# A change to a kernel

A Trainium2 kernel in raw Bass for eight cores. Each change is traced through the code before it is run; then its result is given, and at the end why.

## The inputs

From the reference program:

~~~python
D_MODEL = 1024
BATCH = 32
SEQ = 2048
DEPTH = 1
EPS = 1e-6
NEG = -1e30
D_FF = 2816
MLA_HEADS = 8
Q_LORA = 256
KV_LORA = 128
QK_NOPE = 64
QK_ROPE = 32
V_HEAD = 64
ROPE_THETA = 10000.0
Q_BLOCK = 128
SWA_HEADS = 8
SWA_KV_HEADS = 2
SWA_HEAD_DIM = 64
WINDOW = 128
REL_BUCKETS = 32
REL_MAX_DIST = 128
MLA_OUT = MLA_HEADS * V_HEAD
SWA_OUT = SWA_HEADS * SWA_HEAD_DIM
D_MIX = MLA_OUT + SWA_OUT
IN_WIDTHS = (Q_LORA, KV_LORA + QK_ROPE, SWA_HEADS * SWA_HEAD_DIM,
             SWA_KV_HEADS * SWA_HEAD_DIM, SWA_KV_HEADS * SWA_HEAD_DIM)
D_IN = sum(IN_WIDTHS)
IN_SPLITS = tuple(int(s) for s in np.cumsum(IN_WIDTHS)[:-1])
kernel_name = "hymba_mla_swa_macaron_t5"
def setup_inputs(seed: int = 0) -> dict:
    key = jax.random.key(seed)
    ks = iter(jax.random.split(key, 32))
    L = DEPTH
    def w(shape, fan_in):
        return jax.random.normal(next(ks), shape, jnp.float32) * fan_in ** -0.5
    def gain(shape):
        return 1.0 + 0.02 * jax.random.normal(next(ks), shape, jnp.float32)
    return {
        "x": jax.random.normal(next(ks), (BATCH, SEQ, D_MODEL), jnp.float32),
        "g_ffn1": gain((L, D_MODEL)),
        "w_ffn1_gate": w((L, D_MODEL, D_FF), D_MODEL),
        "w_ffn1_up": w((L, D_MODEL, D_FF), D_MODEL),
        "w_ffn1_down": w((L, D_FF, D_MODEL), D_FF),
        "g_mix": gain((L, D_MODEL)),
        "w_in": w((L, D_MODEL, D_IN), D_MODEL),
        "g_q_a": gain((L, Q_LORA)),
        "w_q_b": w((L, Q_LORA, MLA_HEADS * (QK_NOPE + QK_ROPE)), Q_LORA),
        "g_kv_a": gain((L, KV_LORA)),
        "w_kv_b": w((L, KV_LORA, MLA_HEADS * (QK_NOPE + V_HEAD)), KV_LORA),
        "attn_sinks": 0.5 * jax.random.normal(next(ks), (L, SWA_HEADS), jnp.float32),
        "rel_bias": 0.5 * jax.random.normal(next(ks), (REL_BUCKETS, SWA_HEADS), jnp.float32),
        "g_out_mla": gain((L, MLA_OUT)),
        "g_out_swa": gain((L, SWA_OUT)),
        "w_o": w((L, D_MIX, D_MODEL), D_MIX),
        "g_ffn2": gain((L, D_MODEL)),
        "w_ffn2_gate": w((L, D_MODEL, D_FF), D_MODEL),
        "w_ffn2_up": w((L, D_MODEL, D_FF), D_MODEL),
        "w_ffn2_down": w((L, D_FF, D_MODEL), D_FF),
        "g_final": gain((D_MODEL,)),
    }
~~~

## The kernel

This version passes the check below. Parts that the changes do not touch are left out, as marked.

~~~python
import contextlib
import math
import numpy as np
import concourse.bass as bass
import concourse.mybir as mybir
from concourse.bass_utils import run_bass_kernel_spmd
F32 = mybir.dt.float32
BF16 = mybir.dt.bfloat16
I32 = mybir.dt.int32
AF = mybir.ActivationFunctionType
ALU = mybir.AluOpType
D = 1024
S = 2048
DFF = 2816
NFC = DFF // 128
T = 512
NTI = S // T
EPS = 1e-6
NEG = -30000.0
SC_MLA = 96.0 ** -0.5
SC_SWA = 0.125
HCH = 12
HALVES = ((0, 12, 0, 0), (12, 10, 1, 0))
QUARTERS = ((0, 6, 0, 0), (6, 6, 0, 6), (12, 5, 1, 0), (17, 5, 1, 5))
NA = 4
NB = 3
NM = 3
NMP = 21
M_COLS = {3: 640, 5: 640, 11: 512}
NHS = 3
FG = 2
MARG = {0: 45.0, 1: 30.0}
MAGIC = 1597463007.0
D_POOL = 1.25
MM = 0.2185
LAT = {"pe": 0.33, "act": 0.22, "dve": 0.18, "pool": 0.3}
SLACK_M = 0.6
SLACK_E = 0.2
LEAD_E = 10.0
DMA_BW = 300e3
DMA_FIX = 2.2
# ... lines 42 to 45 left out
    def __init__(self):
        self.ops = []
        self.last_w = {}
        self.readers = {}
        self.vt = 0.0
        self.m = None
        self.slack = 0.0
# ... lines 53 to 79 left out
    def op(self, eng, reads, writes, fn, dur, vt=None):
        o = Op()
        o.eng, o.reads, o.writes, o.fn, o.dur = eng, tuple(reads), tuple(writes), fn, dur
        o.vt = self.vt if vt is None else vt
        o.m = self.m
        o.kind = "op"
        o.nbytes = 0
        o.slack = self.slack if eng == "pe" else 0.0
        return self._add(o, o.reads, o.writes)
    def dma(self, eng, sem, reads, writes, out, in_, nbytes, vt=None, slack=0.0):
        o = Op()
        sem = sem + "_" + eng
        o.eng, o.reads, o.writes = eng, tuple(reads), tuple(writes)
        o.args = (sem, out, in_)
        o.dur = 0.42 if eng in ("sp", "act") else 0.9
        o.vt = self.vt if vt is None else vt
        o.m = self.m
        o.kind = "dma"
        o.nbytes = nbytes
        o.slack = slack
        return self._add(o, o.reads, o.writes + (("dsem", sem),))
# ... lines 101 to 165 left out
class Tracker:
    def __init__(self, nc, es):
        self.nc = nc
        self.engs = {"pe": nc.tensor, "act": nc.scalar, "dve": nc.vector, "pool": nc.gpsimd, "sp": nc.sync}
        self.sems = {}
        self.cnt = {}
        for e in ("pe", "act", "dve", "pool"):
            self.sems[e] = es.enter_context(nc.semaphore("sem_" + e))
# ... lines 174 to 179 left out
    def dma_sem(self, name):
        if name not in self.dma_sems:
            self.dma_sems[name] = [self.es.enter_context(self.nc.semaphore("dsem_" + name)), 0]
        return self.dma_sems[name]
    def _wait(self, e, tok):
        name, sem, val = tok
        if name == "pe" and e == "pe":
            return
        if self.seen[e].get(name, 0) >= val:
            return
        self.engs[e].wait_ge(sem, val)
        self.seen[e][name] = val
    def _deps(self, e, reads, writes):
        toks = {}
        def add(tok):
            if tok is None:
                return
            if toks.get(tok[0], (None, None, -1))[2] < tok[2]:
                toks[tok[0]] = tok
        for k in reads:
            add(self.last_w.get(k))
        for k in writes:
            add(self.last_w.get(k))
            for t in self.readers.get(k, {}).values():
                add(t)
        for tok in toks.values():
            self._wait(e, tok)
    def _commit(self, tok, reads, writes):
        for k in reads:
            self.readers.setdefault(k, {})[tok[0]] = tok
        for k in writes:
            self.last_w[k] = tok
            self.readers[k] = {}
    def op(self, e, reads, writes, fn):
        self._deps(e, reads, writes)
        inst = fn()
        self.cnt[e] += 1
        inst.then_inc(self.sems[e], 1)
        self._commit((e, self.sems[e], self.cnt[e]), reads, writes)
    def dma(self, q, semname, reads, writes, out, in_):
        self._deps(q, reads, writes)
        s = self.dma_sem(semname)
        if s[1] > 0:
            self._wait(q, ("d_" + semname, s[0], s[1]))
        inst = self.engs[q].dma_start(out=out, in_=in_)
        s[1] += 16
        inst.then_inc(s[0], 16)
        self._commit(("d_" + semname, s[0], s[1]), reads, writes)
def build_program(NSEQ):
    nc = bass.Bass("TRN2", target_bir_lowering=False)
    NT = NSEQ * NTI
    def din(name, shape, dt=F32):
        return nc.dram_tensor(name, list(shape), dt, kind="ExternalInput").ap()
    def dscr(name, shape, dt=BF16):
        return nc.dram_tensor(name, list(shape), dt, kind="Internal").ap()
    xT = din("xT", [NSEQ, D, S])
    outT = nc.dram_tensor("outT", [NSEQ, D, S], F32, kind="ExternalOutput").ap()
# ... lines 237 to 248 left out
    with contextlib.ExitStack() as es:
        es.enter_context(nc.allow_low_precision("bf16 matmul operands, fp32 accumulation"))
        tr = Tracker(nc, es)
        G = Graph()
        base = (nc.sbuf_base + 63) // 64 * 64
        addr = [base]
        def sb(name, shape, dt, at=None):
            per = 4 if dt in (F32, I32) else 2
            for d in shape[1:]:
                per *= d
            off = addr[0] if at is None else at
            t = nc.alloc_sbuf_tensor_at("sb_" + name, list(shape), dt, offset=off)
            if at is None:
                addr[0] = (addr[0] + per + 31) // 32 * 32
            return t
        def here():
            return addr[0]
        h = [sb(f"h{i}", [128, 8, T], F32) for i in range(NHS)]
        aKT = here()
        KT = sb("KT", [128, NTI, 8, T], BF16)
        aVA = here()
        VA = sb("VA", [128, 16, 8, 65], BF16)
        ksz = sb("ksz", [128, 5, 2, 128], BF16)
        VS = sb("VS", [128, 5, 2, 65], BF16)
        aX = here()
        PT = sb("PT", [128, 8, T], BF16)
        um = sb("um", [128, 8, T], BF16, at=aX)
        aY = here()
        QT = sb("QT", [128, 8, T], BF16)
        uo = sb("uo", [128, 8, T], BF16, at=aY)
        QS = sb("QS", [128, 4, T], BF16)
# ... lines 280 to 293 left out
        trM = sb("trM", [128, 256], BF16, at=aW + 2048)
        u1 = sb("u", [128, 8, T], BF16)
        act1 = sb("act", [128, HCH, T], BF16)
        tb = sb("tb", [128, 2, T], F32)
        slotA = [sb(f"slotA{i}", [128, 2048], BF16) for i in range(NA)]
        slotB = [sb(f"slotB{i}", [128, 1536], BF16) for i in range(NB)]
        aF = here()
        acF = sb("acF", [128, T], F32)
        trF = sb("trF", [128, 128], BF16, at=aF)
        slotM = [sb(f"slotM{i}", [128, 1024], BF16) for i in range(NM)]
        Bb = sb("Bb", [128, 2, 8, 128], F32)
        sqF = sb("sqF", [128, 2, T], BF16)
        sqM = sb("sqM", [128, 2, T], BF16)
        sel = sb("sel", [128, 4, 128], BF16)
        gains = sb("gains", [128, 43], F32)
# ... lines 309 to 324 left out
        PS = [es.enter_context(nc.psum_tensor(f"ps{i}", [128, 512], F32)) for i in range(8)]
        def P(b):
            return ("P", b)
        def hk(n, kc):
            return ("h", n % NHS, kc)
        def ktk(ti, hd):
            return [("KT", ti, hd, 0), ("KT", ti, hd, 1)]
        VAALL = [("VA", kb) for kb in range(16)]
        def d_act(n, ap=0):
            return 0.19 + n * 0.000833 + 0.093 * ap
        def d_dve(n, mode=1):
            return 0.16 + n / 960.0 / mode
        first_deps = {}
        def load_x(n, pieces, q, vt, after=()):
            si, ti = divmod(n, NTI)
            w = 8 // pieces
            for i in range(pieces):
                G.dma(q, f"x{n % NHS}_{i}_{pieces}", after, [hk(n, kc) for kc in range(i * w, (i + 1) * w)],
                      h[n % NHS][:, i * w:(i + 1) * w, :],
                      xT[si, i * w * 128:(i + 1) * w * 128, ti * T:(ti + 1) * T].rearrange("(k p) t -> p k t", p=128),
                      w * 128 * T * 4, vt=vt + i * 0.01, slack=15.0 if n >= 2 else 0.0)
        load_x(0, 8, "sp", -5000)
        G.dma("act", "gn", [], [("gains",)], gains[:], gains_in, 22000, vt=-5000)
        G.dma("pool", "c0", [], [("ident",)], ident[:], cst_in[:, 0:128], 65536, vt=-5000)
        G.dma("pool", "c1", [], [("cmin",)], cmin[:], cst_in[:, 128:256], 65536, vt=-4000)
        for i, v in enumerate((1.0 / 1024, 1.0 / 256, 1.0 / 128)):
            G.op("dve", [], [("onesc", i)], lambda i=i, v=v: nc.vector.memset(onesc[:, i:i + 1], v), 0.1, vt=-5000)
# ... lines 352 to 361 left out
        def newton(a, b, w, tag):
            kk = (tag,)
            x, y, t1_, t2_ = b[:, 0, 0:w], b[:, 3, 0:w], b[:, 1, 0:w], b[:, 2, 0:w]
            G.op("dve", [kk], [kk], lambda: nc.vector.tensor_scalar(
                out=t1_.bitcast(I32), in0=x.bitcast(I32), scalar1=1, scalar2=None,
                op0=ALU.logical_shift_right), 0.12)
            G.op("dve", [kk], [kk], lambda: nc.vector.tensor_scalar(
                out=y.bitcast(I32), in0=t1_.bitcast(I32), scalar1=-1.0, scalar2=MAGIC, op0=ALU.mult,
                op1=ALU.add), 0.12)
            for _ in range(3):
                G.op("dve", [kk], [kk], lambda: nc.vector.tensor_tensor(out=t1_, in0=y, in1=y, op=ALU.mult), 0.12)
                G.op("dve", [kk], [kk], lambda: nc.vector.scalar_tensor_tensor(
                    out=t2_, in0=t1_, scalar=-0.5, in1=x, op0=ALU.mult, op1=ALU.mult), 0.12)
                G.op("dve", [kk], [kk], lambda: nc.vector.scalar_tensor_tensor(
                    out=y, in0=t2_, scalar=1.5, in1=y, op0=ALU.add, op1=ALU.mult), 0.12)
        def eps_in(src, skeys, b, w, tag, scale=1.0):
            G.op("dve", skeys, [(tag,)], lambda: nc.vector.tensor_scalar(
                out=b[:, 0, 0:w], in0=src, scalar1=scale, scalar2=EPS, op0=ALU.mult, op1=ALU.add), 0.12)
        def bcast(nw, nwb, tag, ng, bank, trow, tkeys):
            src = nw[:, 3, 0:4 * ng].rearrange("p (g j) -> p g j", j=4)
            G.op("dve", [(tag,)], [(tag + "b",)], lambda: nc.vector.tensor_copy(
                out=nwb[:, 0:ng, 0:4], in_=src), 0.12)
            G.op("dve", [(tag,), (tag + "b",)], [(tag + "b",)], lambda: nc.vector.tensor_tensor(
                out=nwb[:, 0:ng, 4:8], in0=src, in1=nwb[:, 0:ng, 0:4], op=ALU.subtract), 0.12)
            tp = PS[bank][:].bitcast(BF16)
            def tr4():
                inst = None
                for g in range(ng):
                    inst = nc.tensor.transpose(tp[:, g * 128:(g + 1) * 128], nwb[:, g, :], ident[:])
                return inst
            G.op("pe", [(tag + "b",), ("ident",)], [P(bank)], tr4, ng * 0.06)
            G.op("dve", [P(bank)], tkeys, lambda: nc.vector.tensor_copy(
                out=trow[:, 0:ng * 128], in_=tp[:, 0:ng * 128]), 0.2)
        def spread(trow, tkeys, g, bank):
            def mm():
                inst = None
                for j in range(4):
                    inst = nc.tensor.matmul(PS[bank][:, j * 128:(j + 1) * 128], lhsT=sel[:, j, :],
                                            rhs=trow[:, g * 128:(g + 1) * 128], start=(j == 0), stop=True,
                                            skip_group_check=True)
                return inst
            G.op("pe", tkeys + [("sel",)], [P(bank)], mm, 4 * 0.06)
        assert addr[0] <= nc.sbuf_usable_end, (addr[0], nc.sbuf_usable_end)
        G.op("dve", [], [("sel",)], lambda: nc.vector.memset(sel[:], 0.0), 0.3, vt=-4000)
        G.op("dve", [], [("nwFb",)], lambda: nc.vector.memset(nwFb[:], 0.0), 0.1, vt=-4000)
        G.op("dve", [], [("nwMb",)], lambda: nc.vector.memset(nwMb[:], 0.0), 0.2, vt=60)
        G.op("dve", [("ident",), ("sel",)], [("sel",)], lambda: nc.vector.tensor_tensor(
            out=sel[0:32], in0=ident[0:32, 0:4].unsqueeze(2).to_broadcast([32, 4, 128]),
            in1=ident[0:32, 4:8].unsqueeze(2).to_broadcast([32, 4, 128]), op=ALU.add), 0.7, vt=-3000)
        def stat_mm(sq, s, skey, bank, col, first, last, oc=0):
            def mm():
                inst = None
                for j in range(4):
                    inst = nc.tensor.matmul(PS[bank][:, col + j:col + j + 1], lhsT=sq[:, s, j * 128:(j + 1) * 128],
                                            rhs=onesc[:, oc:oc + 1], start=(first and j == 0), stop=last,
                                            skip_group_check=True)
                return inst
            G.op("pe", [skey, ("onesc", oc)], [P(bank)], mm, 0.14)
        def h_stats(n, sq, skey, acc, akey, bank, direct=False):
            hc = h[n % NHS]
            for c in range(8):
                s = c % 2
                G.op("act", [hk(n, c)], [(skey, s)], lambda c=c, s=s: nc.scalar.activation(
                    out=sq[:, s, :], in_=hc[:, c, :], func=AF.Square), d_act(512))
                if direct:
                    stat_mm(sq, s, (skey, s), bank, 0, c == 0, c == 7)
                elif c == 1:
                    G.op("pool", [(skey, 0), (skey, 1)], akey, lambda: nc.gpsimd.tensor_tensor(
                        out=acc, in0=sq[:, 0, :], in1=sq[:, 1, :], op=ALU.add), D_POOL)
                elif 1 < c < 6:
                    G.op("pool", [(skey, s)] + akey, akey, lambda s=s: nc.gpsimd.tensor_tensor(
                        out=acc, in0=sq[:, s, :], in1=acc, op=ALU.add), D_POOL)
                elif c == 6:
                    G.op("pool", [(skey, 0)] + akey, [(skey, 0)], lambda: nc.gpsimd.tensor_tensor(
                        out=sq[:, 0, :], in0=sq[:, 0, :], in1=acc, op=ALU.add), D_POOL)
                    stat_mm(sq, 0, (skey, 0), bank, 0, True, False)
                elif c == 7:
                    stat_mm(sq, 1, (skey, 1), bank, 0, False, True)
        fpos = [0.0]
        phase_at = {}
        a_cnt = [0]
        b_cnt = [0]
        f_bank = [0]
        f_wide = [3]
        def fbank():
            b = f_bank[0] % f_wide[0]
            f_bank[0] += 1
            return b
        cast_first = [True, True]
        done = set()
        later = []
        lead = [1000.0]
        pn = [0]
        ring_a = [(slotA[i][:], [("A", i)]) for i in range(NA)]
        ring_ak = ring_a + [(slotK[i][:], [k for x in range(4) for k in ktk(i // 2, 4 * (i % 2) + x)])
                            for i in range(4)]
        a_ring = [ring_ak]
        def gu_item(f, c):
            ring = a_ring[0]
            s = a_cnt[0] % len(ring)
            a_cnt[0] += 1
            view, keys = ring[s]
            if cast_first[f] and ("A", c) not in done:
                G.dma("pool", f"A{s}", first_deps.pop(c, []) if f == 0 else [], keys, view, wgu_in[f][c], 1150000,
                      vt=fpos[0] - 30)
                later.append(lambda: G.dma("sp", f"As{s}", keys + [("pace", f, pn[0], c)], [("scrA", f, c)], wgu_s[f][c], view,
                                           524288, vt=fpos[0] - 10))
            else:
                G.dma("sp", f"A{s}", [("scrA", f, c)], keys, view, wgu_s[f][c], 524288, vt=fpos[0] - 25)
            return view, keys
        def d_item(f, grp, dc):
            c_lo, nch, hf, off = grp
            i = hf * 8 + dc
            n = nch * 128
            o = off * 128
            if nch <= 6:
                s = b_cnt[0] % (2 * NB)
                b_cnt[0] += 1
                view = slotB[s // 2][:, (s % 2) * 768:(s % 2) * 768 + n]
                keys = [("B", s // 2, s % 2)]
                parts = [1 if off else 0]
            else:
                b_cnt[0] = (b_cnt[0] + 1) // 2 * 2
                s = b_cnt[0] % (2 * NB)
                b_cnt[0] += 2
                view = slotB[s // 2][:, 0:n]
                keys = [("B", s // 2, 0), ("B", s // 2, 1)]
                parts = [0, 1]
            sk = [("scrB", f, i, p) for p in parts]
            if cast_first[f] and ("B", i) not in done:
                G.dma("pool", f"B{s}", [("pace", f, pn[0], 2 if f == 0 else 0)], keys, view, wd_in[f][i][:, o:o + n], 1123 * n // 2, vt=fpos[0] - 24)
                G.dma("sp", f"Bs{s}", keys, sk, wd_s[f][i][:, o:o + n], view, 256 * n, vt=fpos[0] - 5)
            else:
                G.dma("sp", f"B{s}", sk, keys, view, wd_s[f][i][:, o:o + n], 256 * n, vt=fpos[0] - 20)
            return view, keys
        def pe_f(reads, writes, fn, nmm, vt=None):
            G.op("pe", reads, writes, fn, nmm * MM, vt=fpos[0] if vt is None else vt)
            fpos[0] += nmm * MM
        def pre_u(n, gcol, ub, ukey, vt, direct=False):
            G.vt = vt
            hc = h[n % NHS]
            h_stats(n, sqF, "sqF", acF[:], [("acF",)], 7, direct)
            eps_in(PS[7][:, 0:4], [P(7)], nwF, 4, "nwF")
            newton(None, nwF, 4, "nwF")
            bcast(nwF, nwFb, "nwF", 1, 7, trF, [("acF",)])
            spread(trF, [("acF",)], 0, 7)
            for kc in range(8):
                G.op("dve", [hk(n, kc), P(7), ("gains",)], ukey(kc), lambda kc=kc: nc.vector.scalar_tensor_tensor(
                    out=ub[:, kc, :], in0=hc[:, kc, :], scalar=gains[:, gcol + kc:gcol + kc + 1],
                    in1=PS[7][:], op0=ALU.mult, op1=ALU.mult), d_dve(512))
        def ukey1(kc):
            return [("u", kc)]
        def ukey2(kc):
            return ktk(3, kc)
        def ffn(f, tiles, groups, lag=1, hooks={}):
            items = []
            for g in groups:
                items += [("gu", g, lc) for lc in range(g[1])] + [("d", g, dc) for dc in range(8)]
            slots = {}
            tcount = [0]
            def step(k, n, ub, uk, a0):
                kind, grp, i = items[k]
                f_wide[0] = 7 if len(tiles) > 1 and grp is not groups[-1] else 3
                c_lo, nch = grp[0], grp[1]
                view, keys = slots[k]
                hc = h[n % NHS]
                if kind == "gu":
                    w = view.rearrange("p (a k f) -> p a k f", a=2, k=8)
                    UK = [x for kc in range(8) for x in uk(kc)]
                    gb, ubk = fbank(), fbank()
                    def mm(a, bank, lo, hi):
                        inst = None
                        for kc in range(lo, hi):
                            inst = nc.tensor.matmul(PS[bank][:], lhsT=w[:, a, kc, :], rhs=ub[:, kc, :],
                                                    start=(kc == 0), stop=(kc == 7))
                        return inst
                    if k == 0:
                        for kc in range(8):
                            pe_f(uk(kc) + keys, [P(gb)], lambda kc=kc: nc.tensor.matmul(
                                PS[gb][:], lhsT=w[:, 0, kc, :], rhs=ub[:, kc, :], start=(kc == 0),
                                stop=(kc == 7)), 1)
                    else:
# ... lines 544 to 546 left out
                    tcount[0] += 1
                    dv = fpos[0] - lead[0]
                    ak = [("act", a0 + i)]
                    G.op("act", [P(gb)], [("tb", t)], lambda: nc.scalar.activation(
# ... lines 551 to 553 left out
                    G.op("dve", [("tb", t), P(gb)], [("tb", t)], lambda: nc.vector.scalar_tensor_tensor(
                        out=tb[:, t, :], in0=tb[:, t, :], scalar=1.0, in1=PS[gb][:], op0=ALU.add,
                        op1=ALU.mult), d_dve(512), vt=dv)
                    G.op("dve", [("tb", t), P(ubk)], ak, lambda: nc.vector.tensor_tensor(
# ... lines 558 to 560 left out
                w = view.rearrange("p (f d) -> p f d", d=128)
                bank = fbank()
                def mmd(lo, hi):
                    inst = None
                    for c in range(lo, hi):
                        inst = nc.tensor.matmul(PS[bank][:], lhsT=w[:, c, :], rhs=act1[:, a0 + c, :],
                                                start=(c == 0), stop=(c == nch - 1))
                    return inst
                cuts = (0, nch - 3, nch - 2, nch - 1, nch) if dc == 0 else (0, nch // 2, nch)
                for lo, hi in zip(cuts[:-1], cuts[1:]):
                    pe_f([("act", a0 + c) for c in range(lo, hi)] + keys, [P(bank)],
                         lambda lo=lo, hi=hi: mmd(lo, hi), hi - lo)
                G.op("dve", [P(bank), hk(n, dc)], [hk(n, dc)], lambda: nc.vector.scalar_tensor_tensor(
                    out=hc[:, dc, :], in0=PS[bank][:], scalar=0.25, in1=hc[:, dc, :], op0=ALU.mult,
                    op1=ALU.add), d_dve(512), vt=fpos[0] - lead[0])
            for n, *_ in tiles:
                phase_at.setdefault((f, n, "s"), fpos[0])
            for k in range(len(items) + (lag if len(tiles) > 1 else 0)):
                if k in hooks:
                    hooks[k]()
                if k < len(items):
                    kind, grp, i = items[k]
                    pn[0] = tiles[0][0]
                    slots[k] = gu_item(f, grp[0] + i) if kind == "gu" else d_item(f, grp, i)
                    step(k, *tiles[0])
                    for fn in later:
                        fn()
                    later.clear()
                    phase_at[(f, tiles[0][0], "e")] = fpos[0]
                if len(tiles) > 1 and k >= lag:
                    step(k - lag, *tiles[1])
                    phase_at[(f, tiles[1][0], "e")] = fpos[0]
        def final_out(n, vt, last, wide=4):
            si, ti = divmod(n, NTI)
            G.vt = vt
            hc = h[n % NHS]
            h_stats(n, sqF, "sqF", acF[:], [("acF",)], 7, last)
            eps_in(PS[7][:, 0:4], [P(7)], nwF, 4, "nwF")
            newton(None, nwF, 4, "nwF")
            bcast(nwF, nwFb, "nwF", 1, 7, trF, [("acF",)])
            spread(trF, [("acF",)], 0, 7)
            for kc in range(8):
                G.op("dve", [hk(n, kc), P(7), ("gains",)], [hk(n, kc)],
                     lambda kc=kc: nc.vector.scalar_tensor_tensor(
                         out=hc[:, kc, :], in0=hc[:, kc, :], scalar=gains[:, 24 + kc:25 + kc], in1=PS[7][:],
                         op0=ALU.mult, op1=ALU.mult), d_dve(512))
                w = 1 if last else wide
                if (kc + 1) % w == 0:
                    k0 = kc + 1 - w
                    i = k0 // w
                    G.dma("sp" if last else "pool", f"o{n % NHS}_{i}_{w}", [hk(n, k) for k in range(k0, kc + 1)], [],
                          outT[si, k0 * 128:(kc + 1) * 128, ti * T:(ti + 1) * T].rearrange("(k p) t -> p k t", p=128),
                          hc[:, k0:kc + 1, :], w * 262144)
        m_cnt = [0]
        mb_rr = [0]
        pt_rr = [0]
        m_cast = [True]
        ring_m = [(slotM[i][:], [("M", i)]) for i in range(NM)]
        ring_mk = ring_m + [(KT[:, 1 + i // 4, 2 * (i % 4):2 * (i % 4) + 2, :].rearrange("p a t -> p (a t)"),
                             ktk(1 + i // 4, 2 * (i % 4)) + ktk(1 + i // 4, 2 * (i % 4) + 1)) for i in (0, 1, 2, 3, 6, 7)]
        ring_m1 = ring_m + [(KT[:, 2 + i // 4, 2 * (i % 4):2 * (i % 4) + 2, :].rearrange("p a t -> p (a t)"),
                             ktk(2 + i // 4, 2 * (i % 4)) + ktk(2 + i // 4, 2 * (i % 4) + 1)) for i in range(8)]
        m_tile = [0]
        def m_item(i):
            ring = ring_mk if m_cast[0] else ring_m1 if m_tile[0] == 1 else ring_m
            s = m_cnt[0] % len(ring)
            m_cnt[0] += 1
            view, keys = ring[s]
            n = M_COLS.get(i, 1024)
            view = view[:, 0:n]
            if m_cast[0] and i < 13:
                G.dma("pool", f"Mc{s}", [("pace", 0, 0, 13 + i // 2)], keys, view, wm_in[i][:, 0:n], 562 * n)
                G.dma("sp", f"Ms{s}", keys, [("scrM", i)], wm_s[i][:, 0:n], view, 256 * n)
            else:
# ... lines 635 to 640 left out
                ko = ktk(2, 2 * x) + ktk(2, 2 * x + 1)
                wob = KT[:, 2, 2 * x:2 * x + 2, :].rearrange("p a t -> p (a t)")
                G.dma("sp", f"wof{x}", [], kk, wof[:, x, :], wm_in[13 + dc], 524288, vt=v + 4 * dc - 6)
                G.op("dve", kk + [("gains",)], ko,
                     lambda x=x, wob=wob: nc.vector.tensor_tensor(
                         out=wob.rearrange("p (k f) -> p k f", k=8),
                         in0=wof[:, x, :].rearrange("p (k f) -> p k f", k=8),
                         in1=gains[:, 35:43].unsqueeze(2).to_broadcast([128, 8, 128]), op=ALU.mult), 1.3,
                     vt=v + 4 * dc)
                G.dma("sp", f"wob{x}", ko, [("scrM", 13 + dc)], wm_s[13 + dc], wob, 262144, vt=v + 4 * dc)
        MB = (3, 4, 5, 6)
        SB3 = (3, 4, 5)
        def mbank(pool=MB):
            b = pool[mb_rr[0] % len(pool)]
            mb_rr[0] += 1
            return b
            n = M_COLS.get(i, 1024)
            view = view[:, 0:n]
        UMK = [("X", kc) for kc in range(8)]
        def mixer(n):
            si, ti = divmod(n, NTI)
            hc = h[n % NHS]
            G.m = n
            m_tile[0] = n
            G.slack = SLACK_M if 2 < n < NT - 2 else SLACK_E
            t1, t2 = wt[:, 0, :], wt[:, 1, :]
            W0, W1 = ("W", 0), ("W", 1)
            R = [("R", j) for j in range(4)]
            G.dma("sp", "rope", [("pace", 0, 0, 16)] if n == 0 else [], [R[0], R[1]], rope[:].rearrange("p a t -> p (a t)"), rope_in[ti], 524288)
            bst = mbank()
            h_stats(n, sqM, "sqM", t2, [W1], bst, n < 2 or n >= NT - 2)
            eps_in(PS[bst][:, 0:4], [P(bst)], nwM, 4, "nwM")
            newton(None, nwM, 4, "nwM")
            bcast(nwM, nwMb, "nwM", 1, bst, trM, [W1])
            spread(trM, [W1], 0, bst)
            for kc in range(8):
                G.op("dve", [hk(n, kc), P(bst), ("gains",)], [("X", kc)], lambda kc=kc: nc.vector.scalar_tensor_tensor(
                    out=um[:, kc, :], in0=hc[:, kc, :], scalar=gains[:, 8 + kc:9 + kc], in1=PS[bst][:],
                    op0=ALU.mult, op1=ALU.mult), d_dve(512))
            def proj(i, fine=False):
                view, mk = m_item(i)
                b = mbank()
                w = view.rearrange("p (k f) -> p k f", k=8)
                cuts = (0, 1, 2, 3, 4, 5, 6, 7, 8) if fine else (0, 4, 8)
                for lo, hi in zip(cuts[:-1], cuts[1:]):
                    def mm(lo=lo, hi=hi):
                        inst = None
                        for kc in range(lo, hi):
                            inst = nc.tensor.matmul(PS[b][:], lhsT=w[:, kc, :], rhs=um[:, kc, :],
                                                    start=(kc == 0), stop=(kc == 7))
                        return inst
                    G.op("pe", UMK[lo:hi] + mk, [P(b)], mm, MM * (hi - lo))
                return b
            G.dma("sp", "ropek", [("pace", 0, 0, 16)] if n == 0 else [], [R[2]],
                  ropek[:].rearrange("p a j x i -> p (a j x i)"), ropek_in[ti], 131072)
            G.op("dve", [], [R[3]], lambda: nc.vector.memset(kt_tok[:], 0.0), 0.3)
            bq = [proj(0, True), proj(1)]
            bkv = proj(2)
            bst2 = mbank()
            for i, (b, col, oc, first) in enumerate(((bq[0], 0, 1, True), (bq[1], 0, 1, False), (bkv, 4, 2, False))):
                s = i % 2
                G.op("act", [P(b)], [("sqM", s)], lambda b=b, s=s: nc.scalar.activation(
                    out=sqM[:, s, :], in_=PS[b][:], func=AF.Square), d_act(512))
                stat_mm(sqM, s, ("sqM", s), bst2, col, first, i >= 1, oc)
            eps_in(PS[bst2][:, 0:8], [P(bst2)], nwM, 8, "nwM")
            newton(None, nwM, 8, "nwM")
            bcast(nwM, nwMb, "nwM", 2, bst2, trM, [W1])
            spread(trM, [W1], 0, bst2)
            G.op("act", [P(bst2)], [W0], lambda: nc.scalar.copy(out=t1, in_=PS[bst2][:]), d_act(512))
            spread(trM, [W1], 1, bst2)
            G.op("act", [P(bst2)], [W1], lambda: nc.scalar.copy(out=t2, in_=PS[bst2][:]), d_act(512))
            for c in range(2):
                G.op("dve", [P(bq[c]), W0, ("gains",)], [("Z", c)], lambda c=c: nc.vector.scalar_tensor_tensor(
                    out=cqn[:, c, :], in0=PS[bq[c]][:], scalar=gains[:, 32 + c:33 + c], in1=t1,
                    op0=ALU.mult, op1=ALU.mult), d_dve(512))
            G.op("dve", [P(bkv), W1, ("gains",)], [("Z", 2)], lambda: nc.vector.scalar_tensor_tensor(
                out=ckvn[:], in0=PS[bkv][:], scalar=gains[:, 34:35], in1=t2, op0=ALU.mult, op1=ALU.mult), d_dve(512))
            blk = [(4 * ti + j) % 5 for j in range(4)]
            bk = proj(4)
            segs = []
            j = 0
            while j < 4:
                e = j
                while e + 1 < 4 and blk[e + 1] == blk[e] + 1:
                    e += 1
                segs.append((j, e + 1))
# ... lines 727 to 735 left out
            for half, i in enumerate((3, 5)):
                view, mk = m_item(i)
                wv = view.rearrange("p (k f) -> p k f", f=160)
                for j in range(4):
                    def vmm(j=j, half=half, wv=wv):
                        inst = None
                        for k in range(4):
                            kc = 4 * half + k
                            inst = nc.tensor.matmul(PS[bv[j // 2]][:, (j % 2) * 160:(j % 2) * 160 + 160],
                                                    lhsT=um[:, kc, j * 128:(j + 1) * 128], rhs=wv[:, k, :],
                                                    start=(kc == 0 and j % 2 == 0), stop=(kc == 7),
                                                    skip_group_check=True)
                        return inst
                    G.op("pe", UMK[4 * half:4 * half + 4] + mk, [P(bv[j // 2])], vmm, 4 * 0.07)
            for x in range(2):
# ... lines 751 to 765 left out
                for par in range(2):
# ... lines 767 to 769 left out
                    G.op("dve", [("kx", 0), ("kx", 1)], [R[3]], lambda ov=ov, o=o: nc.vector.tensor_tensor(
                        out=ov, in0=kx[:, 0, o:o + 2], in1=kx[:, 1, o:o + 2], op=ALU.add), 0.2)
            bt = mbank()
            ktp = PS[bt][:].bitcast(BF16)
            def ktr():
                inst = None
                for j in range(4):
                    inst = nc.tensor.transpose(ktp[:, j * 128:(j + 1) * 128], kt_tok[:, j, :], ident[:])
                return inst
# ... lines 779 to 793 left out
            def qmm(sl, i):
                b = mbank()
                w = sl[0].rearrange("p (b k f) -> p b k f", k=2, f=128)
                def mm():
                    inst = None
                    for kc in range(2):
                        inst = nc.tensor.matmul(PS[b][:], lhsT=w[:, i, kc, :], rhs=cqn[:, kc, :],
                                                start=(kc == 0), stop=(kc == 1))
                    return inst
                G.op("pe", [("Z", 0), ("Z", 1)] + sl[1], [P(b)], mm, 2 * MM)
                return b
            ba, bb = qmm(qs1, 0), qmm(qs1, 1)
            for x, (p1, p2, op) in enumerate(((ba, bb, ALU.subtract), (bb, ba, ALU.add))):
                G.op("dve", [P(p1), R[0], R[1]], [W0], lambda p1=p1: nc.vector.tensor_tensor(
                    out=t1, in0=PS[p1][:], in1=rope[:, 0, :], op=ALU.mult), d_dve(512))
                G.op("dve", [P(p2), R[0], R[1]], [W1], lambda p2=p2: nc.vector.tensor_tensor(
                    out=t2, in0=PS[p2][:], in1=rope[:, 1, :], op=ALU.mult), d_dve(512))
                G.op("dve", [W0, W1], [("Z", 3)], lambda op=op: nc.vector.tensor_tensor(
                    out=qr[:], in0=t1, in1=t2, op=op), d_dve(512))
                for pr in range(4):
                    G.op("dve", [("Z", 3)], [("Y", 2 * pr, 1 + x), ("Y", 2 * pr + 1, 1 + x)],
# ... lines 815 to 825 left out
            for pr in range(4):
                b = mbank()
                G.op("pe", [("Z", 2)] + mkv, [P(b)], lambda b=b, pr=pr: nc.tensor.matmul(
                    PS[b][:], lhsT=wkv[:, pr * 128:(pr + 1) * 128], rhs=ckvn[:], start=True, stop=True), MM)
                for x in range(2):
                    eng = "act" if x == 0 else "dve"
                    def cp(b=b, x=x, pr=pr, eng=eng):
                        o, i = KT[0:64, ti, 2 * pr + x, :], PS[b][64 * x:64 * x + 64, :]
                        if eng == "act":
                            return nc.scalar.copy(out=o, in_=i)
                        return nc.vector.tensor_copy(out=o, in_=i)
                    G.op(eng, [P(b)], [("KT", ti, 2 * pr + x, 0)], cp, d_act(512) if x == 0 else d_dve(512))
            for j in range(4):
                b = mbank()
                kb = 4 * ti + j
                G.op("pe", [("Z", 2)] + mkv, [P(b)], lambda b=b, j=j: nc.tensor.matmul(
                    PS[b][:], lhsT=ckvn[:, j * 128:(j + 1) * 128], rhs=wkv[:, 512:1024], start=True, stop=True), MM)
                G.op("act", [P(b)], [("VA", kb)], lambda b=b, kb=kb: nc.scalar.copy(
                    out=VA[:, kb, :, 0:64], in_=PS[b][:].rearrange("p (h d) -> p h d", h=8)), d_act(512))
            nkb = 4 * ti + 4
            steps = [(hd, kb) for hd in range(8) for kb in range(nkb)]
            LA = 5
            info = {}
            def emit_scores(i):
# ... lines 850 to 852 left out
                N = T - q0
                kti, kk = divmod(kb, 4)
                b = mbank(SB3)
                G.op("pe", ktk(kti, hd) + [("Y", hd, 0), ("Y", hd, 1), ("Y", hd, 2)], [P(b)], lambda: nc.tensor.matmul(
                    PS[b][:, 0:N], lhsT=KT[:, kti, hd, kk * 128:(kk + 1) * 128], rhs=QT[:, hd, q0:T],
                    start=True, stop=True), MM * N / 512)
                ps = pt_rr[0] % 8
                pt_rr[0] += 1
# ... lines 861 to 866 left out
            def emit_pv(i):
# ... lines 868 to 870 left out
                def mm():
                    inst = None
                    for j in range(j0, 4):
                        inst = nc.tensor.matmul(PS[ob][:, j * 65:(j + 1) * 65],
                                                lhsT=PT[:, ps, (j - j0) * 128:(j - j0 + 1) * 128],
                                                rhs=VA[:, kb, hd, :], start=(kb == 0 and j == 0),
                                                stop=(kb == 4 * ti + j), skip_group_check=True)
                    return inst
                G.op("pe", [("X", ps), ("VA", kb)], [P(ob)], mm, 0.034 * (4 - j0))
# ... lines 880 to 893 left out
            def whichs_of(j):
                return ([0] if 4 * ti + j > 0 else []) + [1]
            def swa_scores(j):
                for g in range(2):
                    for wh in whichs_of(j):
                        bl = (4 * ti + j - 1 + wh) % 5
                        b = mbank(SB3)
                        G.op("pe", [("ksz", bl, g, 0)] + [("QS", pr) for pr in range(4)], [P(b)],
                             lambda b=b, bl=bl, g=g: nc.tensor.matmul(
                                 PS[b][:], lhsT=ksz[:, bl, g, :], rhs=QS[:, :, j * 128:(j + 1) * 128],
                                 start=True, stop=True), MM)
                        G.op("dve", [P(b)] + [("Bb", 4 * g + x) for x in range(4)], [P(b)],
                             lambda b=b, g=g, wh=wh: nc.vector.scalar_tensor_tensor(
                                 out=PS[b][:], in0=PS[b][:], scalar=SC_SWA,
                                 in1=Bb[:, wh, 4 * g:4 * g + 4, :].rearrange("p h q -> p (h q)"),
                                 op0=ALU.mult, op1=ALU.add), d_dve(512))
                        ps = pt_rr[0] % 8
                        pt_rr[0] += 1
# ... lines 912 to 914 left out
            def swa_pv(j):
                sl = j % 2
                for g in range(2):
                    ob = 6
                    def pv(g=g):
                        inst = None
                        first = True
                        wl = whichs_of(j)
                        for hh in range(4):
                            for wi, wh in enumerate(wl):
                                ps, bl = pts[(j, g, wh)]
                                inst = nc.tensor.matmul(PS[ob][:, hh * 65:(hh + 1) * 65],
                                                        lhsT=PT[:, ps, hh * 128:(hh + 1) * 128],
                                                        rhs=VS[:, bl, g, :], start=first,
                                                        stop=(wi == len(wl) - 1), skip_group_check=True)
                                first = False
                        return inst
                    G.op("pe", [("X", pts[(j, g, wh)][0]) for wh in whichs_of(j)] +
                         [("VS", pts[(j, g, wh)][1]) for wh in whichs_of(j)], [P(ob)], pv, 0.28)
                    ov = PS[ob][:, 0:260].rearrange("p (h c) -> p h c", c=65)
                    G.op("dve", [P(ob), ("esink",)], [("den", g)], lambda g=g, ov=ov: nc.vector.tensor_tensor(
                        out=den[:, g, :], in0=ov[:, :, 64], in1=esink[:, 4 * g:4 * g + 4], op=ALU.add), 0.16)
                    G.op("dve", [("den", g)], [("den", g)], lambda g=g: nc.vector.reciprocal(
                        out=den[:, g, :], in_=den[:, g, :]), 0.18)
# ... lines 939 to 943 left out
            def swa_stats(j):
                sl = j % 2
                G.op("act", [R[j]], [("sqM", 0), ("ssq", j)], lambda: nc.scalar.activation(
                    out=sqM[:, 0, :], in_=om[:, j, :], func=AF.Square, accum_out=ssq[:, j, 0:1]), d_act(512) + 0.1)
                G.op("act", [("Z", 2 * sl), ("Z", 2 * sl + 1)], [("sqM", 1), ("ssq", j)],
                     lambda: nc.scalar.activation(out=sqM[:, 1, :], in_=osw[:, sl, :], func=AF.Square,
                                                  accum_out=ssq[:, j, 1:2]), d_act(512) + 0.1)
            def swa_finish(p):
# ... lines 952 to 967 left out
                    def trn(sl=sl, pt=pt):
                        inst = None
                        for c in range(8):
                            inst = nc.tensor.transpose(pt[:, c * 128:(c + 1) * 128],
                                                       onb[:, sl, c * 128:(c + 1) * 128], ident[:])
                        return inst
# ... lines 974 to 985 left out
            UOK = [("Y", c, x) for c in range(8) for x in range(3)]
            for dc in range(8):
# ... lines 988 to 991 left out
                    def mm(lo=lo, hi=hi, b=b, w=w):
                        inst = None
                        for kc in range(lo, hi):
                            inst = nc.tensor.matmul(PS[b][:], lhsT=w[:, kc, :], rhs=uo[:, kc, :],
                                                    start=(kc == 0), stop=(kc == 7))
                        return inst
                    G.op("pe", UOK + mk, [P(b)], mm, 4 * MM)
                G.op("dve", [P(b), hk(n, dc)], [hk(n, dc)], lambda b=b, dc=dc: nc.vector.tensor_tensor(
                    out=hc[:, dc, :], in0=PS[b][:], in1=hc[:, dc, :], op=ALU.add), d_dve(512))
            mb_rr[0] = 0
            G.m = None
            G.slack = 0.0
        one = lambda n, a0=0: (n, u1, ukey1, a0)
        two = lambda n, a0=0: (n, u2, ukey2, a0)
        outs = []
        def flush():
            for m in outs:
                final_out(m, fpos[0] + 1, False)
                if m + 3 < NT:
                    load_x(m + 3, 1, "pool", fpos[0] + 2)
            outs.clear()
        def precast(kind, i, n, c, v):
            if kind == "A":
                G.dma("pool", f"cv{i % 8}", [("pace", 0, n, c)], [("scrA", 1, i)], wgu_s[1][i], wgu_in[1][i], 786432, vt=v)
            else:
                G.dma("pool", f"cw{i % 8}", [("pace", 0, n, c)], [("scrB", 1, i, 0), ("scrB", 1, i, 1)], wd_s[1][i],
                      wd_in[1][i], 862000, vt=v)
            done.add((kind, i))
        late = [("A", i) for i in range(12, NFC)] + [("B", i) for i in range(8, 16)]
        PA, PB = late[:8], late[8:14]
        pre_u(0, 0, u1, ukey1, -2000, True)
        first_deps.update({0: [hk(0, 4)], 1: [hk(0, 5)], 2: [hk(0, 7)]})
        first_deps.update({i: [hk(1, min(7, 2 * i - 5))] for i in range(3, 8)})
        def second():
            load_x(1, 4, "sp", -4900, [hk(0, 7)])
            pre_u(1, 0, u2, ukey2, -1500, True)
        ffn(0, [one(0), two(1, 6)], QUARTERS, 3, {2: second})
        cast_first[0] = False
        a_ring[0] = ring_a
        for x, i in enumerate(PA):
            precast(i[0], i[1], 0, 8 + x * 13 // len(PA), 90 + x * 130 // len(PA))
        fold_wo(fpos[0] + 4)
        load_x(2, 2, "sp", 80, [("pace", 0, 0, 9)])
        G.dma("sp", "bt", [("pace", 0, 0, 12)], [("Bb", hd) for hd in range(8)], Bb[:].rearrange("p w h q -> p (w h q)"), bt_in,
              1048576, vt=90)
        G.dma("sp", "mi", [("pace", 0, 0, 12)], [("W", 0)], mi[:].rearrange("p w q -> p (w q)"), cst_in[:, 256:512], 131072, vt=89)
        G.op("dve", [("W", 0)] + [("Bb", hd) for hd in range(8)], [("Bb", hd) for hd in range(8)],
             lambda: nc.vector.tensor_tensor(out=Bb[:], in0=Bb[:],
                                             in1=mi[:].unsqueeze(2).to_broadcast([128, 2, 8, 128]), op=ALU.add),
             2.4, vt=120)
        seq = [(0, 2), (1, 0), (1, 1)]
        for n in range(3, NT):
            seq += [(0, n), (1, n - 1)]
        seq.append((1, NT - 1))
        if NT >= 16:
            k = seq.index((0, NT - 1))
            seq[k - 1], seq[k] = seq[k], seq[k - 1]
        for f, n in seq:
            if f == 1:
                mixer(n)
                m_cast[0] = False
            pre_u(n, 16 * f, u1, ukey1, fpos[0] - 24, n >= NT - 2 and f == 1 or n < 2 + (f == 0))
            flush()
            b0 = fpos[0]
            lead[0] = LEAD_E if (f, n) in ((0, 2), (1, 0), (1, NT - 3), (1, NT - 2)) else 1000.0
            ffn(f, [one(n)], HALVES)
            if (f, n) == (0, 2):
                for x, i in enumerate(PB):
                    precast(i[0], i[1], 2, 4 + x * 16 // len(PB), b0 + 25 + x * 90 // len(PB))
            if f == 1:
                cast_first[1] = False
                outs.append(n)
        final_out(NT - 1, fpos[0] - 25, True)
        win = {}
        if NT >= 16:
            a, b = phase_at[(0, NT - 2, "e")], phase_at[(1, NT - 1, "s")] - 14.0
            win[NT - 2] = (a, (a + b) / 2)
            win[NT - 1] = ((a + b) / 2, b)
        by_m = {}
        for o in G.ops:
            if o.m is not None:
                by_m.setdefault(o.m, []).append(o)
        prev = 0.0
        for n in sorted(by_m):
            if n not in win:
                win[n] = (max(prev, phase_at[(0, n, "e")]), phase_at[(1, n, "s")] - MARG.get(n, 28.0))
            w0, w1 = win[n]
            prev = w1
            tot = 0.0
            pos = []
            for o in by_m[n]:
                pos.append(tot)
# ... lines 1084 to 1092 left out
        for nm, s in tr.dma_sems.items():
            if nm[0] == "o":
                nc.gpsimd.wait_ge(s[0], s[1])
                nc.sync.wait_ge(s[0], s[1])
        nc_span[0] = G
    return nc
nc_span = [None]
def _t5_bucket(dist):
    n = np.maximum(dist, 0)
    max_exact = 16
    nf = np.maximum(n, 1).astype(np.float32)
    large = max_exact + (np.log(nf / max_exact) / math.log(128 / max_exact) * (32 - max_exact)).astype(np.int32)
    large = np.minimum(large, 31)
    return np.where(n < max_exact, n, large)
# ... lines 1107 to 1136 left out
def _kc(w):
    K, F = w.shape
    return np.ascontiguousarray(w.reshape(K // 128, 128, F).transpose(1, 0, 2))
# ... lines 1140 to 1180 left out
    def gl(g):
        return np.asarray(g, f32).reshape(-1, 128).T
# ... lines 1183 to 1189 left out
_PROG_CACHE = {}
def kernel(**inputs):
    x = np.asarray(inputs["x"], np.float32)
    B = x.shape[0]
# ... lines 1194 to 1210 left out
~~~

## The check

Each version is built for the chip and then run in the instruction-level simulator with its race detector on. The run must end, and the outputs must be finite and agree with the reference within bounds. A version can fail by a data race, a semaphore race, a deadlock, NaN or inf, wrong values, a read of memory that it has not written, or a refusal by the build. The simulator fills memory that was never written with NaN and refuses most reads of bytes that still belong to an earlier tile. The race detector takes semaphore waits and drains, with what follows from them, as order. Queue order serves between TensorE's matmuls and transposes, except in the row-tile case below; on another engine it does not order a compute instruction's write after an earlier compute instruction's read, whatever the distance. It also counts as data races, when nothing orders them, two engines on one PSUM bank and 32-partition quadrant, reads included; two matmuls from different row tiles of one tiling mode into one bank and quadrant; and two Pool instructions in which different Q7 cores both read or both write the same 16 partitions, the cores being counted from each operand's start partition. A wait on an engine's compute instruction covers its earlier compute instructions. Most reads of SBUF or PSUM bytes last written under another tensor's name are refused, padding included.

## Change 1, to the kernel above

~~~diff
--- before.py
+++ after.py
@@ -417,7 +417,7 @@
                                             skip_group_check=True)
                 return inst
             G.op("pe", [skey, ("onesc", oc)], [P(bank)], mm, 0.14)
-        def h_stats(n, sq, skey, acc, akey, bank, direct=False):
+        def h_stats(n, sq, skey, acc, akey, bank, direct=False, full=False):
             hc = h[n % NHS]
             for c in range(8):
                 s = c % 2
@@ -428,13 +428,17 @@
                 elif c == 1:
                     G.op("pool", [(skey, 0), (skey, 1)], akey, lambda: nc.gpsimd.tensor_tensor(
                         out=acc, in0=sq[:, 0, :], in1=sq[:, 1, :], op=ALU.add), D_POOL)
-                elif 1 < c < 6:
+                elif 1 < c < 6 or full and c == 6:
                     G.op("pool", [(skey, s)] + akey, akey, lambda s=s: nc.gpsimd.tensor_tensor(
                         out=acc, in0=sq[:, s, :], in1=acc, op=ALU.add), D_POOL)
                 elif c == 6:
                     G.op("pool", [(skey, 0)] + akey, [(skey, 0)], lambda: nc.gpsimd.tensor_tensor(
                         out=sq[:, 0, :], in0=sq[:, 0, :], in1=acc, op=ALU.add), D_POOL)
                     stat_mm(sq, 0, (skey, 0), bank, 0, True, False)
+                elif full:
+                    G.op("pool", [(skey, 1)] + akey, [(skey, 1)], lambda: nc.gpsimd.tensor_tensor(
+                        out=sq[:, 1, :], in0=sq[:, 1, :], in1=acc, op=ALU.add), D_POOL)
+                    stat_mm(sq, 1, (skey, 1), bank, 0, True, True)
                 elif c == 7:
                     stat_mm(sq, 1, (skey, 1), bank, 0, False, True)
         fpos = [0.0]
@@ -497,10 +501,10 @@
         def pe_f(reads, writes, fn, nmm, vt=None):
             G.op("pe", reads, writes, fn, nmm * MM, vt=fpos[0] if vt is None else vt)
             fpos[0] += nmm * MM
-        def pre_u(n, gcol, ub, ukey, vt, direct=False):
+        def pre_u(n, gcol, ub, ukey, vt, direct=False, full=False):
             G.vt = vt
             hc = h[n % NHS]
-            h_stats(n, sqF, "sqF", acF[:], [("acF",)], 7, direct)
+            h_stats(n, sqF, "sqF", acF[:], [("acF",)], 7, direct, full)
             eps_in(PS[7][:, 0:4], [P(7)], nwF, 4, "nwF")
             newton(None, nwF, 4, "nwF")
             bcast(nwF, nwFb, "nwF", 1, 7, trF, [("acF",)])
@@ -594,7 +598,7 @@
             si, ti = divmod(n, NTI)
             G.vt = vt
             hc = h[n % NHS]
-            h_stats(n, sqF, "sqF", acF[:], [("acF",)], 7, last)
+            h_stats(n, sqF, "sqF", acF[:], [("acF",)], 7, last, True)
             eps_in(PS[7][:, 0:4], [P(7)], nwF, 4, "nwF")
             newton(None, nwF, 4, "nwF")
             bcast(nwF, nwFb, "nwF", 1, 7, trF, [("acF",)])
@@ -668,7 +672,7 @@
             R = [("R", j) for j in range(4)]
             G.dma("sp", "rope", [("pace", 0, 0, 16)] if n == 0 else [], [R[0], R[1]], rope[:].rearrange("p a t -> p (a t)"), rope_in[ti], 524288)
             bst = mbank()
-            h_stats(n, sqM, "sqM", t2, [W1], bst, n < 2 or n >= NT - 2)
+            h_stats(n, sqM, "sqM", t2, [W1], bst, n < 2 or n >= NT - 2, 2 < n)
             eps_in(PS[bst][:, 0:4], [P(bst)], nwM, 4, "nwM")
             newton(None, nwM, 4, "nwM")
             bcast(nwM, nwMb, "nwM", 1, bst, trM, [W1])
@@ -1050,7 +1054,8 @@
             if f == 1:
                 mixer(n)
                 m_cast[0] = False
-            pre_u(n, 16 * f, u1, ukey1, fpos[0] - 24, n >= NT - 2 and f == 1 or n < 2 + (f == 0))
+            pre_u(n, 16 * f, u1, ukey1, fpos[0] - 24, n >= NT - 2 and f == 1 or n < 2 + (f == 0),
+                  n > 2)
             flush()
             b0 = fpos[0]
             lead[0] = LEAD_E if (f, n) in ((0, 2), (1, 0), (1, NT - 3), (1, NT - 2)) else 1000.0
~~~

### Trace

1. The diff, hunk by hunk.
   - `h_stats` gains `full=False`.
   - The `1 < c < 6` branch also takes c == 6 when `full`: Pool adds sq slot 0 into `acc`.
   - A new `elif full` branch, reached at c == 7: Pool adds `acc` into sq slot 1, then `stat_mm` on slot 1 with first and last both True, in `bank`, columns 0 to 3.
   - `pre_u` gains `full` and passes it on, with `sqF`, `acF` and bank 7.
   - `final_out` passes True, with `last` as `direct`.
   - `mixer` passes `2 < n`, with `sqM`, `t2` and bank `bst`.
   - The main loop's `pre_u` call passes `n > 2`.

2. Branch order in `h_stats`, full and not direct. The chain is `if direct`, `elif c == 1`, `elif 1 < c < 6 or full and c == 6`, `elif c == 6`, `elif full`, `elif c == 7`. Python binds `and` above `or`, so the third condition is (1<c<6) or (full and c==6).
   - c=0: does the new `elif full` catch it? With direct False, c=0 fails c==1, fails 1<c<6, fails c==6, and then `elif full` is True. So the new branch is taken at c=0 as well as at c=7. The old final test was `elif c == 7`, which c=0 fell through; the new one does not test c.

3. What the c=0 trip emits. `s` is 0. ACT writes `sq[:, 0, :]` = h0 squared. Then `elif full` issues Pool with reads `[(skey, 1)] + akey`, writes `[(skey, 1)]`, `out=sq[:, 1, :], in0=sq[:, 1, :], in1=acc`. At that moment slot 1 holds the remains of an earlier use and `acc` holds an earlier content. Then `stat_mm(sq, 1, (skey, 1), bank, 0, True, True)` puts four columns into `bank`.
   - c=1: ACT rewrites all 512 columns of slot 1 with h1 squared, after the Pool op and the PE read by keys. Pool sets `acc` = sq0 + sq1, not using the old `acc`.
   - c=2 to 6: slot s is added into `acc`; at c=6 s=0, so `acc` = sum of c 0..6.
   - c=7: ACT writes slot 1 with h7 squared; Pool adds `acc` to it; slot 1 = the sum of all eight. `stat_mm` with `first` True: j=0 has `start=True`, j=1..3 have `start=False`.
   So the c=0 data in slot 1 is overwritten, and the question is whether its PSUM product survives into the final sum.

4. Do the c=0 matmul's columns leak? At c=7, `start=(first and j == 0)` is True at j=0. The Trainium skill's PSUM page says `first_mm` clears the has_written bits over the whole 2 KiB bank in the quadrants written; M is 128 columns of `lhsT`, so all four quadrants. Column 0 is overwritten; columns 1, 2, 3 then find bits clear and overwrite. The c=0 values are discarded. The numbers from c=7 are the full sum. Closed for values, if nothing between reads the bank.

5. What do the c=0 operands hold: finite, own bytes, written? Take each caller.
   `pre_u`/`final_out`: `acF` is F32 [128, 512]; `trF` is a BF16 [128,128] tile under another name at the same offset `aF`, covering bytes 0 to 255 of each partition. `bcast(nwF, nwFb, "nwF", 1, 7, trF, [("acF",)])` writes `trow[:, 0:128]` through `trF` in every `pre_u` and `final_out`. So after any such call, the first 256 bytes of `acF` were last written under the name `sb_trF`.
   In the old code, the first access to `acc` in each `h_stats` was the c=1 write `out=acc`, which covers all 512 F32, so a later read of `acc` met bytes last written under `acF`. Direct calls never touch it.
   With full, the c=0 Pool op reads `in1=acc` before that write. The last writer of bytes 0 to 255 is `trF`'s copy.

6. Is there such a call reached? The first with full and not direct. The `seq` begins (0,2), (1,0), (1,1), (0,3), ... `pre_u` for (0,2): `n > 2` False, direct is n < 3, True. After (1,0), `outs` has 0, and `flush()` in the (1,1) iteration calls `final_out(0, ..., False)`: `direct` = False, `full` = True. At c=0 Pool reads `acF[:]`.
   Earlier writers of those bytes: `pre_u(0, ...)`, `pre_u(1, ...)`, `pre_u` for (0,2), (1,0) and (1,1): n=0 and 1 with f=1 give `n < 2` True, so direct. None writes `acF` at all; each writes `trF`. So bytes 0 to 255 of `acF` belong to `trF`, and bytes 256 to 2047 were never written by any printed line before this op. The left-out lines could hold a memset of `acF`, but a memset at the start would still precede the `trF` copies. The key `("acF",)` orders the Pool read after the copy; order does not make the bytes its own.
   In this op every partition and all 512 columns are read, so the `trF` range is included. The check refuses most reads of bytes last written under another tensor's name, and the simulator fills never-written memory with NaN.

7. Could the scheduler move the c=0 op past the c=1 write? The Pool c=0 op reads key `("acF",)` and the c=1 op writes it, so a reader-before-writer dependency holds in recorded order. `schedule` and `_add` are left out; the Tracker's keys order whichever sequence is emitted, and the graph records c=0 first. In the mixer the same shape appears: `trM` sits at `aW + 2048`, and `t2` is `wt[:, 1, :]`; at n=3 c=0 would read W1 as `acc`. This is later.

8. Remaining places. Pool operands are SBUF only (`sq`, `acc`), which the Trainium skill's PSUM page requires since GpSimd cannot touch PSUM. BF16 and F32 mixing is as in the earlier adds. Rounding the full sum to BF16 in slot 1 costs at most about 0.4% in each partial, averaged over 128 partitions: small. Both `stat_mm` groups carry the P(bank) key, so no bank conflict arises.

9. Weighing. Final sums would be right, because c=1 rewrites `acc` and slot 1 and the c=7 start clears the bank. Before that, `final_out(0)` at c=0 reads all of `acF`, whose first 256 bytes were last written under `trF` and whose rest no printed line has written. This is met on every schedule that keeps the recorded key order, ahead of any output error. If the read were allowed, NaN would stay in slot 1 and bank 7 until overwritten, so a NaN finding is the second possibility. The forecast is a refused read of bytes that are not the tile's own.

Verdict before the run: it reads memory that it has not written, or goes out of bounds (chance of passing: 4 in 100).

### Result

The version read memory that it had not written, or went out of bounds.

~~~text
RuntimeError: Attempt to read data for sbuf tensor sb_acF_77 (id: 40) accessed memory that's potentially conflicting with
  - sb_trF_78 (line 260, 
~~~

## Trying a fix

Steps 2 to 6 found this fault: `elif full` does not test c, so the c == 0 trip adds `acc` before any write of it. In the message `sb_acF_77` is that `acc`, and `sb_trF_78` is the tile at `aF` that `bcast` last wrote over its first 256 bytes.

~~~diff
--- before.py
+++ after.py
@@ -436,5 +436,5 @@
                         out=sq[:, 0, :], in0=sq[:, 0, :], in1=acc, op=ALU.add), D_POOL)
                     stat_mm(sq, 0, (skey, 0), bank, 0, True, False)
-                elif full:
+                elif full and c == 7:
                     G.op("pool", [(skey, 1)] + akey, [(skey, 1)], lambda: nc.gpsimd.tensor_tensor(
                         out=sq[:, 1, :], in0=sq[:, 1, :], in1=acc, op=ALU.add), D_POOL)
~~~

With `full and c == 7`, c == 0 emits only its Square, as before the change, and the c == 1 add writes all of `acc` before its first read, in the mixer's `t2` too. Slot 1 then gets all eight squares and one `stat_mm` with start at j == 0 writes the four columns. The Pool add at c == 7 touches equal partitions and is ordered by keys. What remains is a different emitted order and one more bf16 rounding, both small risks. Chance of passing: 91 in 100.

The patched version passed the check.

The run confirms that with the new branch confined to c == 7 the refused read is gone and the outputs agree; it was not run on a chip. The patch cures the fault, adds no order and keeps the whole change. It does not prove each caller's hunk alone. The forecast's "one more bf16 rounding" holds only for the c == 7 square: in total, the rounding of the partial sum moves from c == 6 to c == 7.

## Why change 1 failed

The deciding rule is the check's: most reads of bytes last written under another tensor's name are refused, this Pool add's of `acc` included, and key order does not make them the reader's own. The alias at `aF` also stood in the passing kernel, where the c = 1 write of all of `acc` came before every read of it in a call. Which call raised the refusal is not printed; likely `final_out(0, ...)`.

Only the checker objects, by the code: the c = 0 results in slot 1 and in the bank would be overwritten before anything uses them for the sum, as steps 3 and 4 show (not run on a chip).

The trace in hindsight. The forecast was right. Step 2 decided it, by running the branch chain at c = 0; steps 5 and 6 turned that into the reported read. The result settles the doubt that a left-out line might have made the bytes `acF`'s own before the read. Step 6's claim on bytes 256 to 2047 rested on printed lines only, and the message does not test it. Step 7 rested on the left-out `schedule` and `_add` for the emitted order; its mixer case at n = 3 was not reported. The patched version has neither early read, since its branch needs c == 7.

To carry over. When a flag is added as a branch in an if/elif chain inside a loop, run the chain for every index, including those that used to fall through, and check that an accumulator is read only where the bytes read were last written under its own name; where it shares its address with another tensor, a write through the other name undoes that.
